# Overlapping the last up-projection tiles with the start of the down-projection: split tile tails, a hand-ordered hand-over, new PSUM bank tags and an in-order load queue

A Trainium2 kernel in Tile, reviewed for correctness before it was run.

## The reference

~~~python
import jax, jax.numpy as jnp
from jax import lax
import numpy as np
D_MODEL = 1024
BATCH = 1
SEQ = 1024
DEPTH = 1
CHUNK = 64
HEAD_DIM = 64
A_HEADS = 4
A_LEFT_CHUNKS = 8
A_MAX_REL = 128
B_HEADS = 4
C_HEADS = 4
IDX_HEADS = 4
IDX_DIM = 64
TOPK_MAX = 256
N_BRANCH = 3
MIX_W = 256
D_FF = 2816
CONV_W = 3
Q_BLOCK = 128
ROPE_THETA = 10000.0
EPS = 1e-6
NEG = -1e30
COL_SIZES = (MIX_W, MIX_W, MIX_W,
             MIX_W, MIX_W, MIX_W, B_HEADS,
             MIX_W, HEAD_DIM, HEAD_DIM,
             IDX_HEADS * IDX_DIM, IDX_DIM, IDX_HEADS,
             N_BRANCH * D_MODEL)
N_IN = sum(COL_SIZES)
kernel_name = "hybrid_streaming_encoder"
def _rmsnorm(x, g):
    xf = x.astype(jnp.float32)
    y = xf * lax.rsqrt(jnp.mean(xf * xf, axis=-1, keepdims=True) + EPS)
    return (y * g.astype(jnp.float32)).astype(x.dtype)
def _rope(x, cos, sin):
    xf = x.astype(jnp.float32)
    x1, x2 = jnp.split(xf, 2, axis=-1)
    c = cos[None, :, None, :]
    s = sin[None, :, None, :]
    return jnp.concatenate([x1 * c - x2 * s, x1 * s + x2 * c], axis=-1).astype(x.dtype)
def _blocks_to_seq(out):
    nb, b, blk, h, d = out.shape
    return out.transpose(1, 0, 2, 3, 4).reshape(b, nb * blk, h, d)
def _chunk_band_attention(q, k, v, rel_table):
    S = q.shape[1]
    dh = q.shape[-1]
    n_chunks = S // CHUNK
    pad = A_LEFT_CHUNKS * CHUNK
    band = pad + CHUNK
    kp = jnp.pad(k, ((0, 0), (pad, 0), (0, 0), (0, 0)))
    vp = jnp.pad(v, ((0, 0), (pad, 0), (0, 0), (0, 0)))
    qi = jnp.arange(CHUNK)
    kj = jnp.arange(band)
    rel = qi[:, None] + pad - kj[None, :]
    bias = rel_table[:, jnp.clip(rel, -A_MAX_REL, A_MAX_REL) + A_MAX_REL].astype(jnp.float32)
    scale = dh ** -0.5
    def one_chunk(n):
        start = n * CHUNK
        qc = lax.dynamic_slice_in_dim(q, start, CHUNK, axis=1)
        kc = lax.dynamic_slice_in_dim(kp, start, band, axis=1)
        vc = lax.dynamic_slice_in_dim(vp, start, band, axis=1)
        s = jnp.einsum('bqhd,bkhd->bhqk', qc, kc).astype(jnp.float32) * scale + bias
        valid = (start - pad + kj) >= 0
        s = jnp.where(valid[None, None, None, :], s, NEG)
        p = jax.nn.softmax(s, axis=-1).astype(v.dtype)
        return jnp.einsum('bhqk,bkhd->bqhd', p, vc)
    return _blocks_to_seq(lax.map(one_chunk, jnp.arange(n_chunks)))
def _forgetting_attention(q, k, v, log_f):
    S = q.shape[1]
    dh = q.shape[-1]
    cum = jnp.cumsum(log_f, axis=1).transpose(0, 2, 1)
    kpos = jnp.arange(S)
    scale = dh ** -0.5
    def one_block(i):
        start = i * Q_BLOCK
        qb = lax.dynamic_slice_in_dim(q, start, Q_BLOCK, axis=1)
        cq = lax.dynamic_slice_in_dim(cum, start, Q_BLOCK, axis=2)
        s = jnp.einsum('bqhd,bkhd->bhqk', qb, k).astype(jnp.float32) * scale
        s = s + cq[..., :, None] - cum[:, :, None, :]
        qpos = start + jnp.arange(Q_BLOCK)
        s = jnp.where((kpos[None, :] <= qpos[:, None])[None, None], s, NEG)
        p = jax.nn.softmax(s, axis=-1).astype(v.dtype)
        return jnp.einsum('bhqk,bkhd->bqhd', p, v)
    return _blocks_to_seq(lax.map(one_block, jnp.arange(S // Q_BLOCK)))
def _indexed_sparse_attention(q, k, v, q_idx, k_idx, w_idx):
    S = q.shape[1]
    dh = q.shape[-1]
    topk = min(TOPK_MAX, S // 4)
    chunk_k = jnp.arange(S) // CHUNK
    scale = dh ** -0.5
    def one_block(i):
        start = i * Q_BLOCK
        qb = lax.dynamic_slice_in_dim(q, start, Q_BLOCK, axis=1)
        qib = lax.dynamic_slice_in_dim(q_idx, start, Q_BLOCK, axis=1)
        wb = lax.dynamic_slice_in_dim(w_idx, start, Q_BLOCK, axis=1).astype(jnp.float32)
        logits = jnp.einsum('bqhd,bkd->bqhk', qib, k_idx).astype(jnp.float32)
        score = jnp.einsum('bqh,bqhk->bqk', wb, jax.nn.relu(logits))
        chunk_q = (start + jnp.arange(Q_BLOCK)) // CHUNK
        adm = chunk_k[None, :] <= chunk_q[:, None]
        score = jnp.where(adm[None], score, NEG)
        _, sel = lax.top_k(score, topk)
        sel_ok = chunk_k[sel] <= chunk_q[None, :, None]
        k_sel = jax.vmap(lambda kk, ii: kk[ii])(k, sel)
        v_sel = jax.vmap(lambda vv, ii: vv[ii])(v, sel)
        s = jnp.einsum('bqhd,bqkd->bhqk', qb, k_sel).astype(jnp.float32) * scale
        s = jnp.where(sel_ok[:, None], s, NEG)
        p = jax.nn.softmax(s, axis=-1).astype(v.dtype)
        return jnp.einsum('bhqk,bqkd->bqhd', p, v_sel)
    return _blocks_to_seq(lax.map(one_block, jnp.arange(S // Q_BLOCK)))
def _hybrid_mixer(h, w_in, b_gate, rel_table, b_forget, w_branch, w_out, cos, sin):
    B_, S, _ = h.shape
    z = h @ w_in
    offs = np.cumsum(np.array(COL_SIZES))[:-1].tolist()
    (qa, ka, va, qb, kb, vb, fb, qc, kc, vc, qi, ki, wi, zg) = jnp.split(z, offs, axis=-1)
    heads = lambda t, n: t.reshape(B_, S, n, -1)
    ya = _chunk_band_attention(heads(qa, A_HEADS), heads(ka, A_HEADS), heads(va, A_HEADS), rel_table)
    log_f = jax.nn.log_sigmoid(fb.astype(jnp.float32) + b_forget.astype(jnp.float32))
    yb = _forgetting_attention(heads(qb, B_HEADS), heads(kb, B_HEADS), heads(vb, B_HEADS), log_f)
    qc_r = _rope(heads(qc, C_HEADS), cos, sin)
    kc_r = _rope(kc[:, :, None, :], cos, sin)[:, :, 0, :]
    qi_r = _rope(heads(qi, IDX_HEADS), cos, sin) * (IDX_DIM ** -0.5)
    ki_r = _rope(ki[:, :, None, :], cos, sin)[:, :, 0, :]
    wi_s = wi * (IDX_HEADS ** -0.5)
    yc = _indexed_sparse_attention(qc_r, kc_r, vc, qi_r, ki_r, wi_s)
    gates = jax.nn.sigmoid(zg.reshape(B_, S, N_BRANCH, D_MODEL) + b_gate)
    merged = (gates[:, :, 0] * (ya.reshape(B_, S, MIX_W) @ w_branch[0])
              + gates[:, :, 1] * (yb.reshape(B_, S, MIX_W) @ w_branch[1])
              + gates[:, :, 2] * (yc.reshape(B_, S, MIX_W) @ w_branch[2]))
    return merged @ w_out
def _conv_ffn(h, w_up, conv_w, conv_b, w_down):
    a, g = jnp.split(h @ w_up, 2, axis=-1)
    a = lax.conv_general_dilated(a, conv_w[:, None, :], window_strides=(1,),
                                 padding=[(CONV_W - 1, 0)],
                                 dimension_numbers=('NWC', 'WIO', 'NWC'),
                                 feature_group_count=D_FF) + conv_b
    return (jax.nn.gelu(a) * g) @ w_down
def setup_inputs(seed: int = 0) -> dict:
    key = jax.random.key(seed)
    ks = jax.random.split(key, 16)
    f32 = jnp.float32
    nrm = lambda k, shape, s: jax.random.normal(k, shape, f32) * s
    return {
        'x': nrm(ks[0], (BATCH, SEQ, D_MODEL), 1.0),
        'c': nrm(ks[1], (BATCH, D_MODEL), 1.0),
        'w_ada': nrm(ks[2], (DEPTH, D_MODEL, 6 * D_MODEL), D_MODEL ** -0.5),
        'b_ada': nrm(ks[3], (DEPTH, 6 * D_MODEL), 0.01),
        'norm_g': 1.0 + nrm(ks[4], (DEPTH, 4, D_MODEL), 0.05),
        'w_in': nrm(ks[5], (DEPTH, D_MODEL, N_IN), D_MODEL ** -0.5),
        'b_gate': nrm(ks[6], (DEPTH, N_BRANCH, D_MODEL), 0.01),
        'rel_table': nrm(ks[7], (DEPTH, A_HEADS, 2 * A_MAX_REL + 1), 0.2),
        'b_forget': jax.random.uniform(ks[8], (DEPTH, B_HEADS), f32, 1.0, 4.0),
        'w_branch': nrm(ks[9], (DEPTH, N_BRANCH, MIX_W, D_MODEL), MIX_W ** -0.5),
        'w_out': nrm(ks[10], (DEPTH, D_MODEL, D_MODEL), D_MODEL ** -0.5),
        'w_up': nrm(ks[11], (DEPTH, D_MODEL, 2 * D_FF), D_MODEL ** -0.5),
        'conv_w': nrm(ks[12], (DEPTH, CONV_W, D_FF), CONV_W ** -0.5),
        'conv_b': nrm(ks[13], (DEPTH, D_FF), 0.01),
        'w_down': nrm(ks[14], (DEPTH, D_FF, D_MODEL), D_FF ** -0.5),
    }
def reference(x, c, w_ada, b_ada, norm_g, w_in, b_gate, rel_table, b_forget, w_branch, w_out,
              w_up, conv_w, conv_b, w_down):
    S = x.shape[1]
    pos = jnp.arange(S, dtype=jnp.float32)
    inv_freq = ROPE_THETA ** (-jnp.arange(0, HEAD_DIM, 2, dtype=jnp.float32) / HEAD_DIM)
    ang = pos[:, None] * inv_freq[None, :]
    cos, sin = jnp.cos(ang), jnp.sin(ang)
    c_act = jax.nn.silu(c)
    for l in range(DEPTH):
        mod = (c_act @ w_ada[l] + b_ada[l])[:, None, :]
        sh1, sc1, g1, sh2, sc2, g2 = jnp.split(mod, 6, axis=-1)
        h = _rmsnorm(x, norm_g[l, 0]) * (1.0 + sc1) + sh1
        y = _hybrid_mixer(h, w_in[l], b_gate[l], rel_table[l], b_forget[l], w_branch[l], w_out[l], cos, sin)
        x = x + g1 * _rmsnorm(y, norm_g[l, 1])
        h = _rmsnorm(x, norm_g[l, 2]) * (1.0 + sc2) + sh2
        y = _conv_ffn(h, w_up[l], conv_w[l], conv_b[l], w_down[l])
        x = x + g2 * _rmsnorm(y, norm_g[l, 3])
    return x
_drawn_inputs = setup_inputs
def setup_inputs(seed=0):
    import zlib
    import numpy as np
    out = dict(_drawn_inputs(seed))
    spreads = {}
    factors = {'b_ada': 2.851, 'b_gate': 28.165, 'rel_table': 4.098, 'conv_b': 8.0}
    for name, (base, spread) in spreads.items():
        noise = np.random.default_rng([zlib.crc32(name.encode()), seed]).standard_normal(out[name].shape)
        drawn = base * np.exp(spread * noise) if base else spread * noise
        out[name] = __import__('jax').numpy.asarray(drawn.astype(out[name].dtype))
    for name, factor in factors.items():
        out[name] = (out[name] * factor).astype(out[name].dtype)
    return out
~~~

## The kernel before

This version passed the check below.

Parts that the change does not touch are left out, as marked.

~~~python
from contextlib import ExitStack
import concourse.bass as bass
import concourse.tile as tile
from concourse import mybir
from concourse._compat import with_exitstack
F32 = mybir.dt.float32
F32R = mybir.dt.float32r
BF = mybir.dt.bfloat16
I32 = mybir.dt.int32
AF = mybir.ActivationFunctionType
OP = mybir.AluOpType
PSUM = bass.MemoryType.PSUM
DRAM = bass.MemoryType.DRAM
P = 128
S = 1024
D = 1024
KD = D // P
NB = S // P
HALF = 512
DH = 64
NF = 2816 // P
N_IN = 5320
TOPK = 256
EPS = 1e-6
N_RAW, N_E, N_K4, N_B4, N_STK, N_PT, N_BI, N_P4 = 3, 5, 7, 7, 4, 2, 1, 12
AHEAD = 1
N_T2 = 3
HAND_FROM = 11
N_HELD = 2
LATE_M = (1, 3, 5, 7)
ADA_AT = (1, 2, 3, 4, 5, 6, 7, 8, 11, 13, 15, 17)
RELOAD = (1, 3, 5)
BB = "s"
N_F4 = 2
PARTS0 = ((0, 256), (256, 512))
N_FIRST = 3
UP_POS = 2
PRIO_S = 0
D_AHEAD = 2
D_LOAD = 2
L_AHEAD = 4
YG_POOL = (2, 2, 2, 2, 2, 2, 2, 1)
N_BANKS = {"d": 2, "s": 3, "n": 3}
RATE_IDX = 0.3
PRIO = 0
FPRIO = 100
PULLS = (1, 0.7, 0.7, 1.25, 1.25, 0, 0)
RATES = (.45, .45, .45, .45, .45, .35)
NEG = -1e30
C_QA, C_KA, C_VA = 0, 256, 512
C_QB, C_KB, C_VB, C_FB = 768, 1024, 1280, 1536
C_QC, C_KC, C_VC = 1540, 1796, 1860
C_QI, C_KI, C_WI, C_ZG = 1924, 2180, 2244, 2248
@with_exitstack
def encoder_layer(ctx: ExitStack, tc: tile.TileContext, x, w_ada, w_in, w_branch, w_out, w_up, w_down,
# ... lines 56 to 61 left out
    const = ctx.enter_context(tc.tile_pool(name="const", bufs=1))
    hp = ctx.enter_context(tc.tile_pool(name="hp", bufs=2))
    rawp = ctx.enter_context(tc.tile_pool(name="rawp", bufs=N_RAW))
    w4p = ctx.enter_context(tc.tile_pool(name="w4p", bufs=4))
    k4p = ctx.enter_context(tc.tile_pool(name="k4p", bufs=N_K4))
    small = ctx.enter_context(tc.tile_pool(name="small", bufs=4))
    psum = ctx.enter_context(tc.tile_pool(name="psum", bufs=2, space=PSUM))
    dram = ctx.enter_context(tc.tile_pool(name="dram", bufs=1, space=DRAM))
    x1_spill = dram.tile([S, D], F32, name="x1_spill")
    y_spill = dram.tile([3, 2, P, S], F32, name="y_spill")
    qc_spill = dram.tile([2, P, S], F32, name="qc_spill")
    M_spill = dram.tile([KD, P, 2, S], F32, name="M_spill")
    L_spill = dram.tile([(NF - 2) // 2, 7, P, S], F32, name="L_spill")
    F_spill = dram.tile([2, 2, P, S], F32, name="F_spill")
    kk_spill = dram.tile([P, S], F32, name="kk_spill")
    vB_spill = dram.tile([2, P, S], F32, name="vB_spill")
    z_spill = {n: dram.tile([P, S], F32, name=f"z_spill_{n}") for n in ("Aq1", "Ak1", "Bq0", "Bk0", "Bq1", "Bk1")}
    gate_spill = dram.tile([3 * KD - len(LATE_M), P, S], F32, name="gate_spill")
    hh = hp.tile([P, KD, S], F32R, tag="h", name="hh")
    hl = hp.tile([P, KD, S], F32R, tag="h", name="hl")
    def raw4(name, shape=(P, 1024), dt=F32):
        return rawp.tile(list(shape), dt, tag="raw", name=name, bufs=N_RAW)
    def e4(name, shape=(P, 1024), dt=F32):
        return rawp.tile(list(shape), dt, tag="e", name=name, bufs=N_E)
    def k4(name, dt=F32, shape=(P, 1024)):
        return k4p.tile(list(shape), dt, tag="k4", name=name)
    def f4(name, dt=F32, shape=(P, 1024)):
        return k4p.tile(list(shape), dt, tag="f4", name=name, bufs=N_F4)
    def w4(name, shape):
        return w4p.tile(list(shape), F32R, tag="w4", name=name)
    def bank(tag, name):
        return psum.tile([P, HALF], F32, tag=tag, name=name, bufs=N_BANKS[tag])
    def sm(name, cols=1, dt=F32):
        return small.tile([P, cols], dt, tag=f"sm{cols}", name=name, bufs=40 if cols == 1 else 6)
    scp = ExitStack()
    sc_pool = scp.enter_context(tc.tile_pool(name="scores", bufs=1))
    bf_b = sc_pool.tile([P, 4], F32, name="bf_b")
    far = sc_pool.tile([P, 4], F32, name="far")
    boot = ExitStack()
    bootp = boot.enter_context(tc.tile_pool(name="boot", bufs=1))
    va = bootp.tile([112, P], F32, name="va")
    nc.sync.dma_start(va, vec_a)
    vc = bootp.tile([88, P], F32, name="vc")
    nc.sync.dma_start(vc, vec_c)
    dist = bootp.tile([P, P], I32, name="dist")
    pool.iota(dist, pattern=[[1, P]], base=0, channel_multiplier=-1)
    summ = bootp.tile([P, P], I32, name="summ")
    pool.iota(summ, pattern=[[1, P]], base=-(P - 1), channel_multiplier=1)
    ident = const.tile([P, P], F32, name="ident")
    dve.tensor_scalar(ident, dist, 0.0, None, op0=OP.is_equal)
    cmask = sc_pool.tile([P, 2 * P], F32, name="cmask")
# ... lines 113 to 115 left out
    ident_r = sc_pool.tile([P, P], F32R, name="ident_r")
    dve.tensor_scalar(ident_r, dist, 0.0, None, op0=OP.is_equal)
    future = sc_pool.tile([P, P], F32R, name="future")
    dve.tensor_scalar(future, dist, 0.0, NEG, op0=OP.is_gt, op1=OP.mult)
    ones = sc_pool.tile([P, P], F32, name="ones")
    dve.memset(ones, 1.0)
    one = const.tile([P, 1], F32, name="one")
    dve.memset(one, 1.0)
    mhalf = const.tile([P, 1], F32, name="mhalf")
    dve.memset(mhalf, -0.5)
    cols = const.tile([P, 112], F32, name="cols")
    ccol = const.tile([P, 88], F32, name="ccol")
# ... lines 128 to 136 left out
    gate_b = const.tile([P, 24], F32, name="gate_b")
    dve.tensor_scalar(gate_b, cols[:, 88:112], 0.5, None, op0=OP.mult)
    c_act = const.tile([P, KD], F32, name="c_act")
# ... lines 140 to 142 left out
    mod = const.tile([P, 48], F32, name="mod")
    mod_b1 = const.tile([P, 48], F32, name="mod_b1")
# ... lines 145 to 147 left out
    mod_g = const.tile([P, 48], F32, name="mod_g")
    dve.memset(mod_g, 1.0)
    for v, g in ((1, 0), (2, 1), (4, 2), (5, 3)):
        dve.tensor_copy(mod_g[:, v * 8:v * 8 + 8], norm_g[:, g * 8:g * 8 + 8])
    def ada_load(srcs, alloc):
        wv = w_ada.rearrange("(k p) c -> p k c", p=P)
        raw = [alloc(f"ada_raw{g}", (P, 4, 2, P)) for g in range(2)]
# ... lines 155 to 162 left out
    def ada_steps(per_k):
        acc = small.tile([P, 2, 2, P], F32, tag="ada_acc", name="ada_acc", bufs=1)
# ... lines 165 to 185 left out
    def rstd_of(ss, name):
# ... lines 187 to 190 left out
        return r
    def split(raw_ap, shape, name, eng=None, alloc=None):
        hi = (alloc or w4)(name + "h", shape)
        lo = (alloc or w4)(name + "l", shape)
        act.activation(hi, raw_ap, AF.Copy)
        (eng or dve).tensor_tensor(lo, raw_ap, hi.bitcast(F32), op=OP.subtract)
        return hi, lo
    def load_cols(w, c0, name, alloc=raw4, n=P):
        raw = alloc(name, (P, KD, P))
        nc.sync.dma_start(raw[:, :, 0:n], w[:, c0:c0 + n].rearrange("(k p) c -> p k c", p=P))
# ... lines 201 to 212 left out
    scores = {b: sc_pool.tile([P, P * (b + 1)], F32, name=f"sc{b}") for b in range(2, NB)}
    vC = sc_pool.tile([P, NB, DH], F32, name="vC")
    wi = sc_pool.tile([P, NB, 4], F32, name="wi")
    fb = sc_pool.tile([P, NB, 4], F32, name="fb")
    logf = sc_pool.tile([P, NB, 4], F32, name="logf")
    ab = sc_pool.tile([P, NB, 4], F32, name="ab")
# ... lines 219 to 221 left out
    b4p = p1.enter_context(tc.tile_pool(name="b4p", bufs=N_B4))
    def b4(name, shape=(P, 1024), dt=F32):
        return b4p.tile(list(shape), dt, tag="b4", name=name)
# ... lines 225 to 279 left out
    E = mybir.EngineType
# ... lines 281 to 332 left out
    wm2 = split(raw_m[:, :, 0:72], (P, KD, 72), "wm2")
    def rope(halves, name, scale, alloc):
        z = alloc("z_" + name)
        zs = b4("zs_" + name)
# ... lines 337 to 343 left out
        return z
    def stack_q(alloc, z, off, name, eng=None):
        q = alloc(name)
        own, oth = slice(off, off + 64), slice(64 - off, 128 - off)
        act.activation(q[own], z[own], AF.Copy)
        (eng or dve).tensor_tensor(q[oth], z[own], q[own].bitcast(F32), op=OP.subtract)
        return q
    def stack_k(alloc, z, off, name, eng=None):
        k1 = stack_q(alloc, z, off, name + "1", eng)
        k2 = alloc(name + "2")
# ... lines 354 to 371 left out
    for g in range(2):
# ... lines 373 to 379 left out
        dve.tensor_copy(fb[:, gs], pv[:, :, 68:72])
    def v_weights(c0, name, alloc):
        ws = []
        for g in range(2):
# ... lines 384 to 386 left out
        return ws
    def v_steps(ws, v, t, name):
        o = bank("d", f"{name}ps{t}")
        tk = slice(t * P, (t + 1) * P)
# ... lines 391 to 399 left out
    def m_tile(c0, name, evac):
# ... lines 401 to 408 left out
        return prep, steps
    def z_tile(c0, name, scale, into, key, spill=None):
        def evac(o, hf):
            if not hf:
# ... lines 413 to 424 left out
    z_A, z_B, vA, vB, qc_parts = {}, {}, [], [], []
    def values(c0, name, into, spill=None):
        def prep():
            return v_weights(c0, name, w4)
        def steps(ws):
            tiles = into if spill is None else []
            for t in range(NB):
# ... lines 432 to 436 left out
        return prep, steps
    def gate(b, m, done, alloc=None):
        tg = []
        def evac(o, hf):
# ... lines 441 to 523 left out
    TB = list(range(2, NB))
    on_act = {6, 4, 3}
    lim = sc_pool.tile([P, 6], F32, name="lim")
# ... lines 527 to 529 left out
    cnt = sc_pool.tile([P, 6], F32, name="cnt")
    hit = sc_pool.tile([P, 6], I32, name="hit")
    res = sc_pool.tile([P, 6], I32, name="res")
    thr = sc_pool.tile([P, 6], I32, name="thr")
# ... lines 534 to 541 left out
    def select_keys():
        sgn = sc_pool.tile([P, 6], F32, name="sgn")
# ... lines 544 to 558 left out
        below = sc_pool.tile([P, 6], F32, name="below")
        res_f = res.bitcast(F32)
        mag = sc_pool.tile([P, 6], F32, name="mag")
# ... lines 562 to 599 left out
    stk = p2.enter_context(tc.tile_pool(name="stk", bufs=N_STK))
    ptp = p2.enter_context(tc.tile_pool(name="ptp", bufs=N_PT))
    vhp = p2.enter_context(tc.tile_pool(name="vhp", bufs=1))
    bip = p2.enter_context(tc.tile_pool(name="bip", bufs=N_BI))
    def stk_t(n):
        return stk.tile([P, 1024], F32R, tag="stk", name=n)
    def bias_t(n):
        return bip.tile([P, 1024], F32, tag="bias", name=n)
# ... lines 608 to 611 left out
    cum = sc_pool.tile([P, NB, 4], F32, name="cum")
    tot = sc_pool.tile([P, NB, 4], F32, name="tot")
# ... lines 614 to 651 left out
    def weigh(hd, g, probs):
# ... lines 653 to 671 left out
        for a, pr in enumerate(pairs):
# ... lines 673 to 682 left out
            ph = ptp.tile([P, HALF], F32R, tag="ph", name=f"{name}ph{g}_{a}")
            pl = ptp.tile([P, HALF], F32R, tag="pl", name=f"{name}pl{g}_{a}")
# ... lines 685 to 694 left out
    def v_split(pieces, name):
        t = vhp.tile([P, NB, P], F32R, tag="vhl", name=name)
# ... lines 697 to 735 left out
    C = {}
# ... lines 737 to 765 left out
    for n_h, (f, h) in enumerate(heads):
# ... lines 767 to 788 left out
        for g in range(4):
            with tc.high_priority(PRIO):
                pending.append((hd, g, soft(hd, g)))
            if g == 3 and n_h + 1 < len(heads):
# ... lines 793 to 795 left out
                nxt = f2(h2)
            while len(pending) > AHEAD:
                finish_one()
            pull(PULLS[1 + n_h // 2])
    while pending:
        finish_one()
    by_hand.close()
    drain(len(items))
    def late_gate(b, m):
        got = []
        prep, steps = gate(b, m, got.append)
        for _ in steps(prep()):
            pass
        return got[0]
    p2.close()
    scp.close()
    p3 = ExitStack()
    p4p = p3.enter_context(tc.tile_pool(name="p4p", bufs=N_P4))
    def p4(name, shape=(P, 1024), dt=F32):
        return p4p.tile(list(shape), dt, tag="p4", name=name)
    def p4r(name, shape=(P, 1024)):
        return p4(name, shape, F32R)
    M = [None] * KD
    for b in range(3):
        y_s = []
        for j in range(2):
            yt = k4(f"yb{b}_{j}")
            nc.sync.dma_start(yt, y_spill[b, j])
            y_s.append(split(yt, (P, S), f"y{b}_{j}", alloc=lambda n, sh: e4(n, sh, F32R)))
        for m in range(KD):
            wb = p4r(f"wb{b}_{m}", (P, 2, 2, P))
            rb = raw4(f"wbr{b}_{m}", (P, 2, P))
            nc.sync.dma_start(rb, w_branch[b][:, m * P:(m + 1) * P].rearrange("(k p) c -> p k c", p=P))
            act.activation(wb[:, 0], rb, AF.Copy)
            dve.tensor_tensor(wb[:, 1], rb, wb[:, 0].bitcast(F32), op=OP.subtract)
            if b * KD + m in early:
                tg = k4(f"tgb{b}_{m}")
                nc.sync.dma_start(tg, gate_spill[early.index(b * KD + m)])
            else:
# ... lines 835 to 837 left out
            for hf in range(2):
                ts_ = slice(hf * HALF, (hf + 1) * HALF)
                oy = bank("s", f"yp{b}_{m}_{hf}")
                for j in range(2):
                    yhi, ylo = y_s[j]
                    pe.matmul(oy, wb[:, 0, j], yhi[:, ts_], start=(j == 0), stop=False)
                    pe.matmul(oy, wb[:, 0, j], ylo[:, ts_], start=False, stop=False)
                    pe.matmul(oy, wb[:, 1, j], yhi[:, ts_], start=False, stop=(j == 1))
                dst = M[m] if b == 0 else tg
                dve.scalar_tensor_tensor(dst[:, ts_], tg[:, ts_], 1.0, oy, op0=OP.add, op1=OP.mult)
            if b:
                pool.tensor_tensor(M[m], M[m], tg, op=OP.add)
            if b == 2:
                mh = k4(f"Mh{m}", F32R)
                act.activation(mh, M[m], AF.Copy, scale=0.5)
                dve.scalar_tensor_tensor(M[m].bitcast(F32R), M[m], 0.5, mh.bitcast(F32), op0=OP.mult, op1=OP.subtract)
                nc.sync.dma_start(M_spill[m][:, 0], mh.bitcast(F32))
                nc.sync.dma_start(M_spill[m][:, 1], M[m])
    p3.close()
    opp = ctx.enter_context(tc.tile_pool(name="opp", bufs=3))
    def t2(name, shape=(P, HALF)):
        return opp.tile(list(shape), F32, tag="t2", name=name, bufs=N_T2)
    def mod_row(v, halves, banks=None):
        for g in range(2):
            o = banks[g] if banks else bank("s", f"row{v}_{g}")
            for k in range(4):
                c = v * 8 + g * 4 + k
                pe.transpose(o[:, k * P:(k + 1) * P], mod[:, c:c + 1].to_broadcast([P, P]), ident)
            act.activation(halves[g], o, AF.Copy)
    wo = []
    def wo_load(k, eng):
        raw = raw4(f"wo_raw{k}", (P, D))
        nc.sync.dma_start(raw, w_out[k * P:(k + 1) * P, :])
        if k == 0:
# ... lines 872 to 874 left out
        src = raw.rearrange("p (e c) -> p e c", e=2)
        act.activation(hi, src, AF.Copy)
        eng.tensor_tensor(lo, src, hi.bitcast(F32), op=OP.subtract)
        wo.append((hi, lo))
    PLACES = [(n, i) for ns in (("A11", "A12", "A22", "S1"), ("S2", "S4", "S3")) for i in (2, 3) for n in ns]
    class Pass:
        def __init__(self, n_p, blocks, order):
            self.n_p, self.blocks, self.order = n_p, blocks, order
            tags = iter("ddsssn")
            self.o = [[bank(next(tags), f"wo{n_p}o{t}{e}") for e in range(2)] for t in range(len(blocks))]
            self.m = {}
        def step(self, n, ts=None):
            k = self.order[n]
            if k not in self.m:
                self.m[k] = merged(k, slice(self.blocks[0] * P, (self.blocks[-1] + 1) * P))
            hi, lo = wo[k]
            s_ = self.m[k]
            for t in range(len(self.blocks)) if ts is None else ts:
                tk = slice(t * P, (t + 1) * P)
                for e in range(2):
# ... lines 895 to 897 left out
    def normed_r(o, g_row, tmp, name):
        ss2 = sm(name + "ss2", 2)
        junk = small.tile([P, HALF], F32, tag="ada_acc", name=name + "sq", bufs=1)
# ... lines 901 to 906 left out
        return rstd_of(ss, name)
    G1 = k4("G1")
    mod_row(2, (G1[:, 0:HALF], G1[:, HALF:]))
    big = [hp.tile([P, 2, 2, 4, 4, P], F32R, tag="h", name=f"big{j}") for j in range(2)]
    left = {"A11": big[0][:, 0], "A12": big[0][:, 1], "A22": big[1][:, 0], "S1": big[1][:, 1]}
    for n in ("S2", "S4", "S3"):
        left[n] = opp.tile([P, 2, 4, 4, P], F32R, tag="left", name=f"left_{n}")
    def put_left(name, src, i, eng):
        t = left[name]
        act.activation(t[:, 0, i], src, AF.Copy)
        eng.tensor_tensor(t[:, 1, i], src, t[:, 0, i].bitcast(F32), op=OP.subtract)
    class Block:
        def __init__(self, tb):
            self.tb, self.i = tb, tb // 2
            self.x1 = k4(f"x1_{tb}")
            nc.sync.dma_start(self.x1, x[tb * P:(tb + 1) * P, :])
            self.xn2 = k4(f"xn2_{tb}")
        def normed(self, o):
            self.r1 = normed_r(o, G1, self.xn2, f"n1_{self.tb}")
# ... lines 926 to 934 left out
        def turn(self):
            self.pt = [bank("n", f"xT2_{self.tb}_{g}") for g in range(2)]
            for k in range(KD):
                pe.transpose(self.pt[k // 4][:, k % 4 * P:k % 4 * P + P], self.xn2[:, k * P:(k + 1) * P], ident)
        def modulated(self):
            self.h = (k4 if self.tb % 2 else f4)(f"h2_{self.tb}", F32, (P, KD, P))
            for k in range(KD):
                pt = self.pt[k // 4][:, k % 4 * P:k % 4 * P + P]
# ... lines 943 to 948 left out
        def lefts_even(self):
            h = self.h.rearrange("p (a k) c -> p a k c", a=2)
            t = big[0]
            act.activation(t[:, :, 0, self.i], h, AF.Copy)
            dve.tensor_tensor(t[:, :, 1, self.i], h, t[:, :, 0, self.i].bitcast(F32), op=OP.subtract)
        def lefts_odd(self, even):
            i = self.i
            lo, hi = self.h[:, 0:4], self.h[:, 4:8]
            if self.tb < NB - 1:
                s = {n: t2(f"{n}_{i}", (P, 4, P)) for n in ("S1", "S2", "S3", "S4")}
            else:
                s12, s34 = (k4(n, F32, (P, 2, 4, P)) for n in ("s12", "s34"))
                s = dict(S1=s12[:, 0], S2=s12[:, 1], S3=s34[:, 0], S4=s34[:, 1])
            dve.tensor_tensor(s["S1"], lo, hi, op=OP.add)
# ... lines 963 to 973 left out
        def second_norm(self):
# ... lines 975 to 977 left out
            self.modulated()
            self.lefts()
        def lefts(self):
            if self.tb % 2 == 0:
                self.lefts_even()
            else:
                for _ in self.lefts_odd(blk[self.tb - 1]):
                    pass
    w0, w1, w2, cb = (ccol[:, a * NF:(a + 1) * NF] for a in range(4))
    w4_first = lambda n, shape, dt: w4(n, shape)
    R0 = dict(B11=e4, B21=e4, T1=e4, T2=w4_first, B22=w4_first, T3=w4_first, T4=w4_first)
    def up_weights(f):
        wa = load_cols(w_up, f * P, f"ua{f}")
        wg = load_cols(w_up, NF * P + f * P, f"ug{f}")
        b11, b21, b12, b22 = wa[:, 0:4], wa[:, 4:8], wg[:, 0:4], wg[:, 4:8]
        r = {}
        def hi_lo(name, alloc_f):
# ... lines 995 to 1000 left out
        def put(hl_, src, eng):
            act.activation(hl_[0], src, AF.Copy)
            eng.tensor_tensor(hl_[1], src, hl_[0].bitcast(F32), op=OP.subtract)
        b11_, b21_, t1, t2_, b22_ = (hi_lo(n, k4) for n in ("B11", "B21", "T1", "T2", "B22"))
        t3, t4 = (hi_lo(n, f4) for n in ("T3", "T4"))
        def steps():
            put(b11_, b11, dve)
# ... lines 1008 to 1012 left out
            T4 = small.tile([P, 4, P], F32, tag="ada_acc", name=f"T4_{f}", bufs=1) if f else b21
# ... lines 1014 to 1025 left out
    def merged(k, ts_):
        n = ts_.stop - ts_.start
        s = e4(f"m{k}_{ts_.start}", (P, 2, HALF), F32R)
        nc.sync.dma_start(s[:, :, 0:n].bitcast(F32), M_spill[k][:, :, ts_])
        return s
# ... lines 1031 to 1039 left out
    def product(o, l, r, first, last, c0, c1):
        oc = o[:, c0:c1].rearrange("p (i c) -> p i c", c=P)
        for k in range(4):
            lh, ll = (left[l][:, j, c0 // P:c1 // P, k] for j in range(2))
            pe.matmul(oc, r[:, 0, k], lh, start=(first and k == 0), stop=False, skip_group_check=True)
            pe.matmul(oc, r[:, 0, k], ll, start=False, stop=False, skip_group_check=True)
            pe.matmul(oc, r[:, 1, k], lh, start=False, stop=(last and k == 3), skip_group_check=True)
    def up_tile(f, r, parts):
        X, Y, V = bank("d", f"X{f}"), bank("s", f"Y{f}"), bank("n", f"V{f}")
        a, g = e4(f"a{f}"), e4(f"g{f}")
        for c0, c1 in parts:
            def view(t, odd):
                t = t.rearrange("p (i two c) -> p i two c", two=2, c=P)
                return t[:, c0 // P:c1 // P, odd]
            def ps(o):
                return o[:, c0:c1].rearrange("p (i c) -> p i c", c=P)
            p1, p5, u2 = (t2(f"{n}_{f}_{c0}") for n in ("p1", "p5", "u2"))
            product(X, "A11", r["B11"], True, True, c0, c1)
            act.activation(p1[:, c0:c1], X[:, c0:c1], AF.Copy)
            yield
            product(Y, "A12", r["B21"], True, True, c0, c1)
            dve.tensor_tensor(view(a, 0), ps(Y), ps(p1), op=OP.add)
            yield
            product(V, "S1", r["T1"], True, True, c0, c1)
            act.activation(p5[:, c0:c1], V[:, c0:c1], AF.Copy)
            yield
            product(X, "S2", r["T2"], False, True, c0, c1)
            act.activation(u2[:, c0:c1], X[:, c0:c1], AF.Copy)
            yield
            product(V, "S4", r["B22"], False, True, c0, c1)
            dve.tensor_tensor(view(g, 0), ps(V), ps(u2), op=OP.add)
            yield
            product(X, "S3", r["T3"], False, True, c0, c1)
            dve.tensor_tensor(view(g, 1), ps(X), ps(p5), op=OP.add)
            yield
            product(X, "A22", r["T4"], False, True, c0, c1)
            act.activation(view(a, 1), ps(X), AF.Copy)
            yield
        cv = e4(f"cv{f}")
        act.activation(cv, a, AF.Identity, bias=cb[:, f:f + 1], scale=w2[:, f:f + 1])
        dve.scalar_tensor_tensor(cv[:, 1:], a[:, 0:S - 1], w1[:, f:f + 1], cv[:, 1:], op0=OP.mult, op1=OP.add)
        dve.scalar_tensor_tensor(cv[:, 2:], a[:, 0:S - 2], w0[:, f:f + 1], cv[:, 2:], op0=OP.mult, op1=OP.add)
        act.activation(cv, cv, AF.Gelu_apprx_tanh)
        pool.tensor_tensor(cv, cv, g, op=OP.mult)
        down_left(f, cv)
    ORDER = (("A11", "B11"), ("A12", "B21"), ("S1", "T1"), ("S2", "T2"), ("S4", "B22"), ("S3", "T3"), ("A22", "T4"))
    LEFT = [l for l, _ in ORDER]
    def side(t, odd):
        return t.rearrange("p (i two c) -> p i two c", two=2, c=P)[:, :, odd]
    def parts(name):
        t = w4p.tile([P, 2, HALF], F32, tag="w4", name=name)
        return t, [t[:, j].rearrange("p (i c) -> p i c", c=P) for j in range(2)]
    def left_out(t, hi, lo, src, to):
        act.activation(hi.bitcast(F32R), src, AF.Copy)
        dve.tensor_tensor(lo.bitcast(F32R), src, hi, op=OP.subtract)
        nc.sync.dma_start(to, t.rearrange("p j c -> p (j c)"))
    u_first = [None]
    def down_left(f, u):
        def copied(name, src, to):
            t, (hi, lo) = parts(f"{name}_{f}")
            left_out(t, hi, lo, src, to)
        def summed(name, a, b, op):
            t, (hi, lo) = parts(f"{name}_{f}")
            dve.tensor_tensor(lo, a, b, op=op)
            return t, hi, lo
        if f >= NF - 2:
            for odd in range(2):
                copied(f"uf{odd}", side(u, odd), F_spill[f - (NF - 2), odd])
            return
        to = {n: L_spill[f // 2, i] for i, n in enumerate(LEFT)}
        if f % 2 == 0:
            u_first[0] = u
# ... lines 1112 to 1123 left out
        copied("A22", side(u, 1), to["A22"])
    def go(steps, n=1):
        for _ in range(n):
            next(steps)
    def blocks(*tbs):
        for t in tbs:
            blk[t] = Block(t)
        return [blk[t] for t in tbs]
    with tc.manual_schedule(engines={E.Activation, E.DVE, E.Pool, E.PE}):
        b0, b1, b2 = blocks(0, 1, 2)
        pass1 = Pass(1, (3, 4, 5), range(KD))
# ... lines 1135 to 1155 left out
        b2.turn()
        go(left1, 3)
        next(left1, None)
        pass1.step(3)
        b2.modulated()
        b2.lefts_even()
        r, ws = up_weights(0)
        go(ws)
        for n in (4, 5, 6):
            pass1.step(n)
        go(ws, 3)
        b3, b4, b5 = blocks(3, 4, 5)
        for t in range(3):
# ... lines 1169 to 1185 left out
        left3 = b3.lefts_odd(b2)
        go(left3)
        b5.scaled()
        pass2.step(2)
        b4.turn()
        b4.modulated()
        go(left3)
        pass2.step(3)
        b5.turn()
        go(left3)
        next(left3, None)
        b4.lefts_even()
        b5.modulated()
        pass2.step(4)
        left5 = b5.lefts_odd(b4)
        go(left5, 2)
        pass2.step(5)
        go(ws, 2)
        go(left5)
        next(left5, None)
        pass2.step(6)
        pass2.step(7, (0,))
# ... lines 1208 to 1212 left out
        b6.norm2()
        first = up_tile(0, r, PARTS0)
        go(first)
        b7.residual()
        b6.scaled()
        go(first)
        b7.norm2()
        go(first, 3)
        b6.turn()
        b6.modulated()
        b7.scaled()
        go(first)
        b6.lefts_even()
        b7.turn()
        b7.modulated()
        go(first)
        left7 = b7.lefts_odd(b6)
        go(left7)
        go(first, 2)
        go(left7)
        go(first)
        go(left7)
        next(left7, None)
        r, ws = up_weights(1)
        go(ws)
        go(first, 3)
        for _ in ws:
            pass
    before = first
    for f in range(1, NF):
        tile_ = up_tile(f, r, [(0, HALF)])
        go(tile_)
        for _ in before:
            pass
        if f + 1 < NF:
            r, ws = up_weights(f + 1)
            for _ in ws:
                pass
        go(tile_, 5)
        before = tile_
    for _ in before:
        pass
    ring = [opp.tile([P, 4, 2, HALF], F32R, tag="left", name=f"ring{j}") for j in range(3)]
    work = hp.tile([P, NB, S], F32, tag="h", name="work")
    acc = hp.tile([P, NB, S], F32, tag="h", name="acc")
    XB = [bank(t, f"X_{i}") for i, t in enumerate("ddss")]
    VB = [bank(t, f"V_{i}") for i, t in enumerate("snnn")]
    n_left = 0
    def left_load(src):
        nonlocal n_left
        t = ring[n_left // 4 % 3][:, n_left % 4]
        n_left += 1
        nc.sync.dma_start(t.bitcast(F32).rearrange("p j c -> p (j c)"), src)
        return t
    n_right = 0
    def right_split(src, eng, name, alloc=None):
        nonlocal n_right
        n_right += 1
        t = alloc(name, (P, 2, HALF)) if alloc else (f4 if n_right % 4 == 0 else k4)(name, F32R, (P, 2, HALF))
        act.activation(t[:, 0], src, AF.Copy)
        eng.tensor_tensor(t[:, 1], src, t[:, 0].bitcast(F32), op=OP.subtract)
        return t
    def w_load(f, alloc):
        w = alloc(f"wd{f}")
        nc.sync.dma_start(w, w_down[f * P:(f + 1) * P, :])
        return w
    N_C = 5
    loaded = {}
    def chunk_load(c):
        for k in range(2):
            loaded[c, k] = [w_load(4 * c + 2 * k, raw4),
                             w_load(4 * c + 2 * k + 1, e4 if c else (lambda n: work[:, 6 + k]))]
    def view2(t):
        return t.rearrange("p (a b) -> p a b", a=2)
    def all_lefts():
        for c in range(N_C):
            for n in range(len(ORDER)):
                yield [left_load(L_spill[2 * c + k, n]) for k in range(2)]
        yield [[left_load(F_spill[j, odd]) for odd in range(2)] for j in range(2)]
    def prepared(c):
        src = [{}, {}]
        for k in range(2):
            wa, wb = loaded[c, k]
            src[k].update(B11=wa[:, 0:HALF], B12=wa[:, HALF:], B21=wb[:, 0:HALF], B22=wb[:, HALF:])
        def total(k, t, j, name, a, b):
            (pool if c else dve).tensor_tensor(t[:, j], src[k][a], src[k][b], op=OP.subtract)
            src[k][name] = t[:, j]
        tmp = [(view2(work[:, k]), view2(work[:, 2 + k])) for k in range(2)]
        for n, (_, r) in enumerate(ORDER):
            ops = []
            for k in range(2):
                if r == "T1":
                    total(k, tmp[k][0], 0, "T1", "B12", "B11")
                elif r == "T2":
                    total(k, tmp[k][0], 1, "T2", "B22", "T1")
                elif r == "T3":
                    total(k, tmp[k][1], 0, "T3", "B22", "B12")
                elif r == "T4":
                    total(k, tmp[k][1], 1, "T4", "B21", "T2")
                ops.append(right_split(src[k][r], dve, f"{r}_{c}_{k}"))
            yield ops
    def all_prepared():
        for c in range(N_C):
            yield from prepared(c)
    C = {n: [acc[:, 2 * i + o, e * HALF:(e + 1) * HALF] for i in range(4)]
         for n, o, e in (("C11", 0, 0), ("C12", 0, 1), ("C21", 1, 0), ("C22", 1, 1))}
    PLAN = ((XB, True, "C11"), (VB, True, "C11"), (VB, True, "C22"), (XB, False, "C12"), (VB, False, "C12"),
            (XB, False, "C22"), (XB, False, "C21"))
    fin = []
    def final_operands():
        lefts = ahead.pop()
        for j, w in enumerate(last_in):
            fin.append((lefts[j], [right_split(w[:, e * HALF:(e + 1) * HALF], dve, f"wl{j}_{e}",
                                               None if j else w4) for e in range(2)]))
    def final_block(tb, banks):
        xr = (e4 if tb % 3 else raw4)(f"xf{tb}")
        nc.sync.dma_start(xr, x1_spill[tb * P:(tb + 1) * P, :])
        ss2 = sm(f"n3_{tb}ss2", 2)
        i, odd = tb // 2, tb % 2
        y, yg = acc[:, tb], work[:, 4 + i]
        sq = small.tile([P, HALF], F32, tag="ada_acc", name=f"sq{tb}", bufs=1)
        for e in range(2):
            o = banks[e]
            es = slice(e * HALF, (e + 1) * HALF)
            for k in range(2):
                l, r = fin[k][0][odd], fin[k][1][e]
                lh, ll = (l[:, j, i * P:(i + 1) * P] for j in range(2))
                pe.matmul(o, lh, r[:, 0], start=(k == 0), stop=False)
                pe.matmul(o, lh, r[:, 1], start=False, stop=False)
                pe.matmul(o, ll, r[:, 0], start=False, stop=(k == 1))
            dve.tensor_tensor(y[:, es], y[:, es], o, op=OP.add)
            act.activation(sq, y[:, es], AF.Square, accum_out=ss2[:, e:e + 1])
            (pool if e < YG_POOL[tb] else dve).tensor_tensor(yg[:, es], y[:, es], G2[e], op=OP.mult)
        ss = sm(f"n3_{tb}ss")
        dve.tensor_tensor(ss, ss2[:, 0:1], ss2[:, 1:2], op=OP.add)
        r = rstd_of(ss, f"n3_{tb}")
        for e in range(2):
            es = slice(e * HALF, (e + 1) * HALF)
            dve.scalar_tensor_tensor(xr[:, es], yg[:, es], r, xr[:, es], op0=OP.mult, op1=OP.add)
            nc.sync.dma_start(out[tb * P:(tb + 1) * P, es], xr[:, es])
    chunk_load(0)
    lefts = all_lefts()
    ahead = [next(lefts) for _ in range(L_AHEAD)]
    preps = all_prepared()
    ready = [next(preps) for _ in range(D_AHEAD)]
    G2 = [t2(f"G2_{g}") for g in range(2)]
    G2_AT = {0: (40,), 1: (42, 44), 2: (46,)}
    seen = set()
    for c in range(N_C):
        for n, (banks, starts, into) in enumerate(PLAN):
            if n == D_LOAD:
                if c + 1 < N_C:
                    chunk_load(c + 1)
                else:
                    last_in = [w_load(4 * N_C + j, raw4) for j in range(2)]
            nxt_ = next(preps, None)
            if nxt_ is not None:
                ready.append(nxt_)
            nxt_ = next(lefts, None)
            if nxt_ is not None:
                ahead.append(nxt_)
            ops = list(zip(ahead.pop(0), ready.pop(0)))
            for i in range(4):
                o = banks[i]
                for k, (l, r) in enumerate(ops):
                    lh, ll = (l[:, j, i * P:(i + 1) * P] for j in range(2))
                    pe.matmul(o, lh, r[:, 0], start=(starts and k == 0), stop=False, skip_group_check=True)
                    pe.matmul(o, lh, r[:, 1], start=False, stop=False, skip_group_check=True)
                    pe.matmul(o, ll, r[:, 0], start=False, stop=(k == 1), skip_group_check=True)
                dst = C[into][i]
                if (into, i) in seen:
                    dve.tensor_tensor(dst, dst, o, op=OP.add)
                else:
                    act.activation(dst, o, AF.Copy)
                    seen.add((into, i))
            if n == 0:
                for a in G2_AT.get(c, ()):
                    spare = iter((work[:, 4 + a % 4], work[:, 5 + a % 4]))
                    ada_in[a] = ada_load((a, a + 1), lambda n_, sh: next(spare).rearrange(
                        "p (k t c) -> p k t c", k=sh[1], t=sh[2]))
            if n == 5:
                for a in G2_AT.get(c, ()):
                    ada_piece((a, a + 1), ada_in[a], pm=VB[a // 2 % 2])
                if c == 3:
                    mod_row(5, G2, VB)
            if c == N_C - 1:
                if n == 4:
                    final_operands()
                    for i in range(4):
                        final_block(2 * i, VB[i % 2 * 2:i % 2 * 2 + 2])
                elif n == 6:
                    for i in range(4):
                        final_block(2 * i + 1, (VB if i < 2 else XB)[i % 2 * 2:i % 2 * 2 + 2])
def rope_tables():
    import numpy as np
# ... lines 1408 to 1412 left out
def host_arrays(inputs):
# ... lines 1414 to 1416 left out
    vec_a = np.concatenate([g["b_ada"][0].reshape(48, P), g["norm_g"][0].reshape(32, P), g["c"].reshape(8, P),
                            g["b_gate"][0].reshape(24, P)])
    vec_c = np.concatenate([g["conv_w"][0].reshape(3 * NF, P), g["conv_b"][0].reshape(NF, P)])
    return {
        "x": g["x"][0], "w_ada": g["w_ada"][0], "w_in": g["w_in"][0], "w_branch": g["w_branch"][0],
# ... lines 1422 to 1425 left out
def kernel(**inputs):
# ... lines 1427 to 1431 left out
    for name, a in host_arrays(inputs).items():
        arrays[f"in_{name}"] = np.ascontiguousarray(a)
        args[name] = nc.dram_tensor(f"in_{name}", a.shape, mybir.dt.from_np(a.dtype), kind="ExternalInput").ap()
    args["out"] = nc.dram_tensor("out_0", (S, D), F32, kind="ExternalOutput").ap()
    with tile.TileContext(nc, schedule_with_timeline_sim=True) as tc:
        encoder_layer(tc, **args)
    r = run_bass_kernel_spmd(nc, [arrays], core_ids=[0])
    return r.results[0]["out_0"].reshape(1, S, D)
~~~

## The change

The change removes the idle gap between the gated up-projection and the Strassen-style down-projection. The tail of `up_tile` gains two more yield points. The last up tile is then interleaved in a hand-ordered region with the end of the tile before it and with the first two down products, whose operands are prepared as slots become free. The accumulator banks are re-tagged so that the first product can start while the last up tile still holds its `X` bank. The weight loads of a chunk are split in two so that the SP queue can keep program order without stalling.

~~~diff
--- before.py
+++ after.py
@@ -1078,10 +1078,12 @@
         cv = e4(f"cv{f}")
         act.activation(cv, a, AF.Identity, bias=cb[:, f:f + 1], scale=w2[:, f:f + 1])
         dve.scalar_tensor_tensor(cv[:, 1:], a[:, 0:S - 1], w1[:, f:f + 1], cv[:, 1:], op0=OP.mult, op1=OP.add)
         dve.scalar_tensor_tensor(cv[:, 2:], a[:, 0:S - 2], w0[:, f:f + 1], cv[:, 2:], op0=OP.mult, op1=OP.add)
+        yield
         act.activation(cv, cv, AF.Gelu_apprx_tanh)
         pool.tensor_tensor(cv, cv, g, op=OP.mult)
+        yield
         down_left(f, cv)
     ORDER = (("A11", "B11"), ("A12", "B21"), ("S1", "T1"), ("S2", "T2"), ("S4", "B22"), ("S3", "T3"), ("A22", "T4"))
     LEFT = [l for l, _ in ORDER]
     def side(t, odd):
@@ -1238,26 +1240,23 @@
         go(first, 3)
         for _ in ws:
             pass
     before = first
-    for f in range(1, NF):
+    for f in range(1, NF - 1):
         tile_ = up_tile(f, r, [(0, HALF)])
         go(tile_)
         for _ in before:
             pass
-        if f + 1 < NF:
-            r, ws = up_weights(f + 1)
-            for _ in ws:
-                pass
+        r, ws = up_weights(f + 1)
+        for _ in ws:
+            pass
         go(tile_, 5)
         before = tile_
-    for _ in before:
-        pass
     ring = [opp.tile([P, 4, 2, HALF], F32R, tag="left", name=f"ring{j}") for j in range(3)]
     work = hp.tile([P, NB, S], F32, tag="h", name="work")
     acc = hp.tile([P, NB, S], F32, tag="h", name="acc")
-    XB = [bank(t, f"X_{i}") for i, t in enumerate("ddss")]
-    VB = [bank(t, f"V_{i}") for i, t in enumerate("snnn")]
+    XB = [bank(t, f"X_{i}") for i, t in enumerate("sssd")]
+    VB = [bank(t, f"V_{i}") for i, t in enumerate("nnnd")]
     n_left = 0
     def left_load(src):
         nonlocal n_left
         t = ring[n_left // 4 % 3][:, n_left % 4]
@@ -1267,9 +1266,9 @@
     n_right = 0
     def right_split(src, eng, name, alloc=None):
         nonlocal n_right
         n_right += 1
-        t = alloc(name, (P, 2, HALF)) if alloc else (f4 if n_right % 4 == 0 else k4)(name, F32R, (P, 2, HALF))
+        t = alloc(name, (P, 2, HALF)) if alloc else (f4 if n_right % 4 == 0 and n_right > 4 else k4)(name, F32R, (P, 2, HALF))
         act.activation(t[:, 0], src, AF.Copy)
         eng.tensor_tensor(t[:, 1], src, t[:, 0].bitcast(F32), op=OP.subtract)
         return t
     def w_load(f, alloc):
@@ -1277,12 +1276,15 @@
         nc.sync.dma_start(w, w_down[f * P:(f + 1) * P, :])
         return w
     N_C = 5
     loaded = {}
-    def chunk_load(c):
-        for k in range(2):
-            loaded[c, k] = [w_load(4 * c + 2 * k, raw4),
-                             w_load(4 * c + 2 * k + 1, e4 if c else (lambda n: work[:, 6 + k]))]
+    def chunk_load(c, which=(0, 1, 2)):
+        for j in which:
+            if j == 1:
+                for k in range(2):
+                    loaded[c, 1, k] = w_load(4 * c + 2 * k + 1, e4 if c else (lambda n: work[:, 6 + k]))
+            else:
+                loaded[c, 0, j // 2] = w_load(4 * c + j, raw4)
     def view2(t):
         return t.rearrange("p (a b) -> p a b", a=2)
     def all_lefts():
         for c in range(N_C):
@@ -1291,9 +1293,9 @@
         yield [[left_load(F_spill[j, odd]) for odd in range(2)] for j in range(2)]
     def prepared(c):
         src = [{}, {}]
         for k in range(2):
-            wa, wb = loaded[c, k]
+            wa, wb = loaded[c, 0, k], loaded[c, 1, k]
             src[k].update(B11=wa[:, 0:HALF], B12=wa[:, HALF:], B21=wb[:, 0:HALF], B22=wb[:, HALF:])
         def total(k, t, j, name, a, b):
             (pool if c else dve).tensor_tensor(t[:, j], src[k][a], src[k][b], op=OP.subtract)
             src[k][name] = t[:, j]
@@ -1349,43 +1351,85 @@
         for e in range(2):
             es = slice(e * HALF, (e + 1) * HALF)
             dve.scalar_tensor_tensor(xr[:, es], yg[:, es], r, xr[:, es], op0=OP.mult, op1=OP.add)
             nc.sync.dma_start(out[tb * P:(tb + 1) * P, es], xr[:, es])
+    def down_mm(n, ops):
+        banks, starts, _ = PLAN[n]
+        for i in range(4):
+            o = banks[i]
+            for k, (l, r) in enumerate(ops):
+                lh, ll = (l[:, j, i * P:(i + 1) * P] for j in range(2))
+                pe.matmul(o, lh, r[:, 0], start=(starts and k == 0), stop=False, skip_group_check=True)
+                pe.matmul(o, lh, r[:, 1], start=False, stop=False, skip_group_check=True)
+                pe.matmul(o, ll, r[:, 0], start=False, stop=(k == 1), skip_group_check=True)
+            yield
+    seen = set()
+    def down_add(n, i):
+        banks, _, into = PLAN[n]
+        dst = C[into][i]
+        if (into, i) in seen:
+            dve.tensor_tensor(dst, dst, banks[i], op=OP.add)
+        else:
+            act.activation(dst, banks[i], AF.Copy)
+            seen.add((into, i))
+    def next_ops():
+        nxt_ = next(lefts, None)
+        if nxt_ is not None:
+            ahead.append(nxt_)
+        return list(zip(ahead.pop(0), ready.pop(0)))
+    lefts = all_lefts()
+    preps = all_prepared()
+    G2 = [t2(f"G2_{g}") for g in range(2)]
+    G2_AT = {1: (40, 42), 2: (44, 46)}
     chunk_load(0)
-    lefts = all_lefts()
-    ahead = [next(lefts) for _ in range(L_AHEAD)]
-    preps = all_prepared()
-    ready = [next(preps) for _ in range(D_AHEAD)]
-    G2 = [t2(f"G2_{g}") for g in range(2)]
-    G2_AT = {0: (40,), 1: (42, 44), 2: (46,)}
-    seen = set()
+    with tc.manual_schedule(engines={E.Activation, E.DVE, E.Pool, E.PE}):
+        tile_ = up_tile(NF - 1, r, [(0, HALF)])
+        go(tile_)
+        ready = [next(preps)]
+        go(before)
+        go(tile_)
+        go(before)
+        go(tile_)
+        go(before)
+        ahead = [next(lefts) for _ in range(L_AHEAD)]
+        go(tile_)
+        ready.append(next(preps))
+        for _ in before:
+            pass
+        go(tile_)
+        ready.append(next(preps))
+        go(tile_)
+        for _ in down_mm(0, next_ops()):
+            pass
+        go(tile_)
+        for i in range(4):
+            down_add(0, i)
+        ready.append(next(preps))
+        go(tile_)
+        for i, _ in enumerate(down_mm(1, next_ops())):
+            down_add(1, i)
+        go(tile_)
+    for _ in tile_:
+        pass
+    loads = ExitStack()
+    loads.enter_context(tc.manual_schedule(engines={E.SP}))
     for c in range(N_C):
-        for n, (banks, starts, into) in enumerate(PLAN):
-            if n == D_LOAD:
-                if c + 1 < N_C:
-                    chunk_load(c + 1)
-                else:
-                    last_in = [w_load(4 * N_C + j, raw4) for j in range(2)]
-            nxt_ = next(preps, None)
-            if nxt_ is not None:
-                ready.append(nxt_)
-            nxt_ = next(lefts, None)
-            if nxt_ is not None:
-                ahead.append(nxt_)
-            ops = list(zip(ahead.pop(0), ready.pop(0)))
-            for i in range(4):
-                o = banks[i]
-                for k, (l, r) in enumerate(ops):
-                    lh, ll = (l[:, j, i * P:(i + 1) * P] for j in range(2))
-                    pe.matmul(o, lh, r[:, 0], start=(starts and k == 0), stop=False, skip_group_check=True)
-                    pe.matmul(o, lh, r[:, 1], start=False, stop=False, skip_group_check=True)
-                    pe.matmul(o, ll, r[:, 0], start=False, stop=(k == 1), skip_group_check=True)
-                dst = C[into][i]
-                if (into, i) in seen:
-                    dve.tensor_tensor(dst, dst, o, op=OP.add)
-                else:
-                    act.activation(dst, o, AF.Copy)
-                    seen.add((into, i))
+        for n in range(len(PLAN)):
+            if c == N_C - 1 and n == 4:
+                loads.close()
+            if c + 1 < N_C:
+                if n == D_LOAD:
+                    chunk_load(c + 1, (0, 1))
+                elif n == 4:
+                    chunk_load(c + 1, (2,))
+            elif n == D_LOAD:
+                last_in = [w_load(4 * N_C + j, raw4) for j in range(2)]
+            if c or n > 1:
+                nxt_ = next(preps, None)
+                if nxt_ is not None:
+                    ready.append(nxt_)
+                for i, _ in enumerate(down_mm(n, next_ops())):
+                    down_add(n, i)
             if n == 0:
                 for a in G2_AT.get(c, ()):
                     spare = iter((work[:, 4 + a % 4], work[:, 5 + a % 4]))
                     ada_in[a] = ada_load((a, a + 1), lambda n_, sh: next(spare).rearrange(
~~~

## The check

The check is the build for the chip, then a run in the instruction-level simulator with its race detector on. The run must end, and the outputs must be finite and agree with the reference within bounds. The ways it can end:

A. it passes
B. a data race: two accesses to the same memory (SBUF, PSUM or DRAM) that nothing orders, a PSUM bank conflict among them
C. a semaphore race: a wait that different increments can meet, or an increment or clear that is not ordered with a wait and can change what the wait sees
D. deadlock or hang: instructions wait on each other for ever, whether the build finds the cycle, the simulator stops, or the run times out
E. NaN or inf turns up in an output or on the way
F. wrong values: finite, but they differ from the reference by more than the check allows
G. a read of memory that was never written or still holds another tile's data, or an access out of bounds
H. the build refuses the kernel: no space, an operand or instruction that the hardware rules do not allow, or a check of the builder such as low-precision accumulation
I. the chip stops the program with an error

## The review, before the run

**Generator counts.** With one part, `up_tile` now has 9 yields. In the loop each tile takes 1 + 5 = 6, so tile 20 enters the new region with A22, convolution, gelu and `down_left` left. Three `go(before)` and the drain match that. Tile 21 gets nine `go(tile_)`, then `for _ in tile_: pass` runs `down_left(21)`. Tile 0 still takes 13 steps by hand and is drained at f = 1.

**PSUM.** The tags hold d 2, s 3, n 3. `"sssd"` plus `"nnnd"` uses exactly 8.
- `X_0..X_2` need three s banks; `Y21` is last read at step 2, and `down_mm(0)` comes after step 6.
- `X_3` takes `X20`'s d bank, freed by the first `go(before)`.
- `V_3` takes `X21`'s, freed by the ACT copy of step 7, and `down_mm(1)` follows step 8.
- `V21` is last read at step 5.
- `PLAN` and its start flags are unchanged. The ada pieces and `mod_row` use VB only after n = 4, and VB restarts with `start=True` at n = 1.

**SBUF slots in the hand-ordered region**, where a wait on a later instruction would deadlock:
- k4 (7): five weight tiles of tile 21 plus r1, r2 make 7. r3 and r4 come after step 4, when B11 to T2 are free. r5 and r6 follow step 5, and r7 can use B22's slot.
- f4 (2): both are held by T3 and T4 of tile 21. `n_right > 4` keeps r4 out. r8 comes after step 7, when T3 and T4 are done.
- h (2): `work` takes `big[0]`, free after A12 (step 2), and is first read by the second prep after step 4. `acc` takes `big[1]`, free after A22 (step 7), and `down_add(0, i)` follows.
- left (3): S2, S4 and S3 are last read at steps 4, 5 and 6. `ring[0]` and `ring[1]` serve the first four left pairs, and `ring[2]` starts inside `next_ops` after step 6. The loads are traced before step 4, but SP is not hand-ordered there.
- e (5): `cv20` needs `cv18` or `cv19` gone, and their readers in `down_left(19)` depend on nothing in the region.
- t2: `G2` gets its slots at first write, at c = 3.

**SP in program order.** A left load of index i reuses the ring entry of index i−6, whose matmul is already traced. Prep index at (c, n) is 7c+n+2, so the T3 prep that frees `wd{4c}` is traced at (c, 3), before `chunk_load(c + 1, (2,))` at n = 4. Chunk c+1 is first read at n = 5, after all its loads.

The tight case is `last_in` at (4, 2). `wd21` waits for `wd16`, freed by prep 33, traced at (4, 3). Prep 33 needs k4 and f4 slots freed by products up to 29. Their left loads were issued by (3, 4), so there is no cycle.

**Indices.** `loaded[c, 0, j // 2]` gives blocks 4c and 4c+2; `loaded[c, 1, k]` gives 4c+1 and 4c+3, as before. Left index is 7c+n+4, so the F_spill entry arrives at (4, 3) and is still last when `ahead.pop()` runs at (4, 4). The 12 live ring entries then are distinct. `down_left(21)` is traced before that read of F_spill.

**Adaptive columns.** 40 to 47 are finished at c = 1 and 2, and `mod_row(5, ...)` runs at c = 3. Columns 42 and 46 load into `work[:, 6]` and `work[:, 7]`, after every prep of chunk 0 has been traced.

**Numerics.** The products and adds are unchanged. `seen` still makes the first touch of each C block a copy.

**Least trust.** `up_weights(21)` is traced before the hand-ordered region. Its T4 tile needs the f4 slot of T4_20, which is freed only by the first `go(before)` inside the region. If a hand-ordered block had to follow all earlier work of its engines, ACT would deadlock at build. If the block only orders its own instructions, the blocked write is passed over and lands before step 7. The old loop had the same dependency without hand ordering. The second reading fits the way other work is described as free to move.

Chances: A 0.81, B 0.02, C 0.01, D 0.09, E 0.01, F 0.02, G 0.02, H 0.02, I 0.00.

Forecast: A

## The result

The version passed the check. It also gave the right result on a Trainium2 chip.

## Which parts matter

Each of these was run through the same check:

- the change without its part at lines 1082 to 1084 (from `act.activation(cv, cv, AF.Gelu_apprx_tanh)`) of the kernel before: was refused by the build ("StopIteration:  /   line 1479, in kernel: encoder_layer(tc, **args) /   line 1388, in encoder_layer: go(before)")
- the change without its part at lines 1242 to 1242 (from `for f in range(1, NF):`) of the kernel before: was refused by the build ("IndexError: slice (Some(5632), Some(5760), None) for dimension 1 is out of range [0, 5632] for [1024, 5632] /   line 1481, in kernel: encoder_layer(tc, **args) /   line 1249, in encoder_layer: r, ws = up_weights(f + 1)")

## Why

**Step counts decide the hand-over.** With one part, `up_tile` used to stop at seven yields and now stops at nine. In the loop a tile takes `go(tile_)` and `go(tile_, 5)`, six steps. Tile 20 therefore enters the new region with A22, the convolution, the gelu and `down_left` still to do. Three `go(before)` and the drain are exactly that.

The run without the two new yields confirms it. The build stopped with StopIteration at `go(before)`. By count, the first call takes the seventh yield and the second runs off the end.

**The last tile moves out of the loop.** `range(1, NF - 1)` ends at f = 20, where `up_weights(f + 1)` prepares tile 21. With the old range, f = 21 asks for tile 22. Its gate columns start at 2816 + 2816 = 5632, and the build refused the slice 5632 to 5760 of a width of 5632.

**PSUM banks.** `"sssd"` and `"nnnd"` use two d, three s and three n banks, as many as exist. In code order, `down_mm(0)` follows step 6 of tile 21 and precedes step 7, which still writes and copies `X21`.
- `X_0` to `X_2` sit on s, whose last holder `Y21` is read at step 2.
- `X_3` takes the d bank of `X20`, freed by the copy in the first `go(before)`.
- `V_3` takes that of `X21`, and `down_mm(1)` comes after step 8.

The old `"ddss"` would have put `X_1` on the bank of `X21`. The waiter, a matmul of `down_mm(0)`, precedes the holder's last matmuls and copy at step 7. PE would wait for a copy that needs matmuls behind the waiter on PE itself. That is a real cycle (not run).

**SBUF slots.** Five weight tiles of tile 21 plus r1 and r2 fill the seven k4 slots. The operands r3 to r6 come after step 4 has released four, and r7 can use the slot of B22. `acc` is first written by `down_add(0, i)`, after step 7 has read `big[1]` for the last time. `n_right > 4` keeps r4 off the f4 slots of T3 and T4. Without it, r4 would wait for step 6. PE can reach step 6 without that ACT write, so tracing gives a stall and not a cycle (not run).

**Loads in SP order.** A left load of index i reuses the ring entry of index i−6. At (c, n) the load has index 7c+n+4, so it replaces the operand of product 7c+n−2, already traced; the F_spill load at (4, 3), which fills four entries instead of two, also replaces that of product 30, traced by then too. The prep that last reads `wd{4c}` has index 7c+5 and is traced at (c, 3). `chunk_load(c + 1, (2,))`, which reuses that slot, stands at n = 4.

**Values.** `PLAN` and the start flags are unchanged. `seen` still turns the first touch of each C block into a copy, and `down_add(0, i)` stands before every `down_add(1, i)`. Columns 40 to 47 of `mod` are complete at c = 2, before `mod_row(5, G2, VB)` at c = 3.

**Not settled.** The two partial runs test only generator counts and the loop bound. The bank letters, the f4 condition, the split loads and the SP ordering rest on tracing. The order the build chose for the T4 write of `up_weights(21)`, traced before the region but released inside it, is not shown.

## On a chip

A simulator pass leaves open whether PSUM accesses collide on silicon and whether the accumulate bits behave as modelled; the Trainium skill's page "PSUM — Partial Sum Buffer" says that a collision ends in an error status and that cleared bits give wrong sums with no error. The reported chip run gave the right result, so neither harmed that run. Nothing shown says how much time the overlap saves.

## The review in hindsight

The forecast was right. The deciding steps were the count of nine yields against six steps in the loop and three `go(before)`, which the run without the yields bears out, and the bank walk that put `V_3` behind step 7.

One statement is too strong, and another holds on one of its two readings. The slot section opens with "where a wait on a later instruction would deadlock". A wait on a later instruction of another engine closes a cycle only if that instruction is itself stuck behind the waiter. For r4 on f4, PE reaches step 6 regardless, so a stall was the likely cost.

The doubt it ranks highest can be read two ways: "If a hand-ordered block had to follow all earlier work of its engines, ACT would deadlock at build". The f4 slot of T4_20 is released by PE's A22 matmuls. In the region only the A11 product of tile 21 stands before them on PE, and it needs no ACT instruction of the region. If each engine only had to follow its own earlier work, there would be no cycle. If the block as a whole had to follow the earlier work of all its engines, PE would wait for ACT's T4 write and the cycle would be real. The printed code does not say which rule `manual_schedule` follows.

## What to carry to other kernels

When generators are stepped by hand, count the yields of each one against every `go` over its whole life; the run without two yields failed on exactly such a count. When the last trip is peeled off a loop, check that anything fetched for the next trip still stays in range at the new end. For bank tags in a hand-ordered region, list the last reader of each old holder and place it in code order against the first writer of the new one. Where the holder comes later, ask whether its release stands behind the waiter before calling it a deadlock.
